# A change to a kernel

A Trainium2 kernel in raw Bass. Each change is traced through the code before it is run; then its result is given, and at the end why.

## The inputs

From the reference program:

~~~python
D_MODEL = 1024
BATCH = 1
SEQ = 1024
DEPTH = 1
DEC_BATCH = 1
DEC_SEQ = 32
PAST_LEN = 512
CHUNK = 64
N_META = 16
Q_BLOCK = 128
META_PAD = Q_BLOCK - N_META
RET_HEADS = 4
RET_QK_DIM = D_MODEL // 8
RET_V_DIM = D_MODEL // 4
RET_QK_W = RET_HEADS * RET_QK_DIM
RET_V_W = RET_HEADS * RET_V_DIM
FOX_HEADS = 8
FOX_DIM = D_MODEL // 8
FOX_W = FOX_HEADS * FOX_DIM
D_FF = 4 * D_MODEL
ROPE_BASE = 10000.0
EPS = 1e-6
NEG_INF = -1e30
IN_SIZES = (RET_QK_W, RET_QK_W, RET_V_W, RET_V_W, FOX_W, FOX_W, FOX_W, FOX_HEADS, D_MODEL, D_MODEL)
IN_W = 2 * RET_QK_W + 2 * RET_V_W + 3 * FOX_W + FOX_HEADS + 2 * D_MODEL
kernel_name = "hybrid_retention_fox_stream_step"
_drawn_inputs = setup_inputs
def setup_inputs(seed: int = 0) -> dict:
    key = jax.random.key(seed)
    ks = jax.random.split(key, 20)
    nrm = jax.random.normal
    x_prompt = nrm(ks[0], (BATCH, SEQ, D_MODEL), jnp.float32)
    x_sample = nrm(ks[1], (DEC_BATCH, DEC_SEQ, D_MODEL), jnp.float32)
    state_ret = 0.3 * nrm(ks[2], (DEPTH, DEC_BATCH, RET_HEADS, RET_QK_DIM, RET_V_DIM), jnp.float32)
    cache_fox_k = nrm(ks[3], (DEPTH, DEC_BATCH, PAST_LEN, FOX_HEADS, FOX_DIM), jnp.float32)
    cache_fox_v = nrm(ks[4], (DEPTH, DEC_BATCH, PAST_LEN, FOX_HEADS, FOX_DIM), jnp.float32)
    b_forget = jnp.linspace(1.0, 5.0, FOX_HEADS, dtype=jnp.float32)[None, :] + 0.1 * nrm(ks[5], (DEPTH, FOX_HEADS), jnp.float32)
    cache_fox_logf = jax.nn.log_sigmoid(
        b_forget[:, None, None, :] + 0.5 * nrm(ks[6], (DEPTH, DEC_BATCH, PAST_LEN, FOX_HEADS), jnp.float32))
    meta_tokens = nrm(ks[7], (N_META, D_MODEL), jnp.float32)
    norm1_g = 1.0 + 0.02 * nrm(ks[8], (DEPTH, D_MODEL), jnp.float32)
    w_in = nrm(ks[9], (DEPTH, D_MODEL, IN_W), jnp.float32) * D_MODEL ** -0.5
    q_norm_g = 1.0 + 0.02 * nrm(ks[10], (DEPTH, FOX_DIM), jnp.float32)
    k_norm_g = 1.0 + 0.02 * nrm(ks[11], (DEPTH, FOX_DIM), jnp.float32)
    ret_gn_g = 1.0 + 0.02 * nrm(ks[12], (DEPTH, RET_V_W), jnp.float32)
    w_ret_out = nrm(ks[13], (DEPTH, RET_V_W, D_MODEL), jnp.float32) * RET_V_W ** -0.5
    w_fox_out = nrm(ks[14], (DEPTH, FOX_W, D_MODEL), jnp.float32) * FOX_W ** -0.5
    w_o = nrm(ks[15], (DEPTH, D_MODEL, D_MODEL), jnp.float32) * D_MODEL ** -0.5
    norm2_g = 1.0 + 0.02 * nrm(ks[16], (DEPTH, D_MODEL), jnp.float32)
    w_ff1 = nrm(ks[17], (DEPTH, D_MODEL, D_FF), jnp.float32) * D_MODEL ** -0.5
    w_ff2 = nrm(ks[18], (DEPTH, D_FF, D_MODEL), jnp.float32) * D_FF ** -0.5
    return {"x_prompt": x_prompt, "x_sample": x_sample, "state_ret": state_ret,
            "cache_fox_k": cache_fox_k, "cache_fox_v": cache_fox_v, "cache_fox_logf": cache_fox_logf,
            "meta_tokens": meta_tokens, "norm1_g": norm1_g, "w_in": w_in, "b_forget": b_forget,
            "q_norm_g": q_norm_g, "k_norm_g": k_norm_g, "ret_gn_g": ret_gn_g,
            "w_ret_out": w_ret_out, "w_fox_out": w_fox_out, "w_o": w_o, "norm2_g": norm2_g,
            "w_ff1": w_ff1, "w_ff2": w_ff2}
def setup_inputs(seed=0):
    import zlib
    import numpy as np
    out = dict(_drawn_inputs(seed))
    spreads = {}
    factors = {'q_norm_g': 186.898, 'ret_gn_g': 22.17, 'norm2_g': 9.279}
    for name, (base, spread) in spreads.items():
        noise = np.random.default_rng([zlib.crc32(name.encode()), seed]).standard_normal(out[name].shape)
        drawn = base * np.exp(spread * noise) if base else spread * noise
        out[name] = __import__('jax').numpy.asarray(drawn.astype(out[name].dtype))
    for name, factor in factors.items():
        out[name] = (out[name] * factor).astype(out[name].dtype)
    return out
~~~

## The kernel

This version passes the check below. Parts that the changes do not touch are left out, as marked.

~~~python
from contextlib import ExitStack
import concourse.bass as bass
from concourse import mybir
F32 = mybir.dt.float32
F32R = mybir.dt.float32r
ALU = mybir.AluOpType
ACT = mybir.ActivationFunctionType
AX = mybir.AxisListType
P = 128
D = 1024
KC = D // P
SEQ = 1024
NT = SEQ // P
NS = 32
NM = 16
NPAST = 512
# ... lines 17 to 23 stand in the diff
RV = 256
EPS = 1e-6
SCALE = float(P) ** -0.5
NEG = -1e30
W_RQ, W_RV, W_RG, W_FQ, W_FK, W_FV, W_FF, W_GA, W_GB = 0, 1024, 2048, 3072, 4096, 5120, 6144, 6152, 7176
UNIT = 1024
NB = 2
MB = 6
def hybrid_step(nc, x_prompt, x_sample, state_ret, cache_k, cache_v, cache_logf, meta, norm1_g, w_in,
# ... lines 33 to 36 left out
    def sb(name, shape, dt=F32, stack=ctx):
        return stack.enter_context(nc.sbuf_tensor(name, shape, dt))
    def sem(name):
        return ctx.enter_context(nc.semaphore(name))
    def wait(eng, s, value):
        if not isinstance(value, int) or value > 0:
            eng.wait_ge(s, value)
# ... lines 44 to 49 left out
    win = w_in.rearrange("l (k p) n -> p (l k) n", p=P)
# ... lines 51 to 59 left out
    pk = p_k.rearrange("l b t h d -> (l b t) (h d)")
    pv = p_v.rearrange("l b t h d -> (l b t) (h d)")
    plf = p_logf.rearrange("l b t h -> (l b t) h")
    sk = s_k.rearrange("l b t h d -> (l b t) (h d)")
    sv = s_v.rearrange("l b t h d -> (l b t) (h d)")
    slf = s_logf.rearrange("l b t h -> (l b t) h")
    def dram(name, shape, dt=F32):
        return nc.dram_tensor(name, shape, dt, kind="Internal").ap()
    pq = dram("q_rows", (NM + SEQ, D))
    sq = dram("q_rows_sample", (NS, D))
    prv = dram("rv_rows", (NM + SEQ, D))
    srv = dram("rv_rows_sample", (NS, D))
    rot = dram("rotated", (8, P, TALL))
    gates = dram("gates", (3 * KC, P, TOUT))
# ... lines 74 to 87 stand in the diff
    mx = sb("neg_max", [P, 2])
    lsum = sb("row_sum", [P, 2])
    linv = sb("row_sum_inv", [P, 2])
    bfT = sb("b_forget_col", [FH, 1])
# ... lines 92 to 104 stand in the diff
        ("probs", [P, 2, SEQ + NM], F32), ("fqT", [P, TOUT], F32), ("probsT", [P, NT + 1, P], F32),
        ("fkcT", [P, NPAST], F32), ("rot_tmp", [P, 2, 2, 360], F32), ("fkT", [P, SEQ + NM + NS], F32),
        ("fq_rows", [P, NT, P], F32), ("few_rows", [P, P], F32), ("fk_rows", [P, NT, P], F32),
        ("fk_rows_c", [P, NC, P], F32),
        ("negc_rows", [P, SEQ + NM + NPAST + NS], F32), ("fv_rows", [P, NT, P], F32), ("fv_rows_m", [P, P], F32), ("fv_rows_s", [P, P], F32),
        ("fv_rows_c", [P, NC, P], F32),
        ("fox_stage", [P, TOUT], F32), ("ret_loads", [P, 3848], F32), ("negc_masked", [P, TOUT], F32)])
    (_, mT, state, sTd, kd, qg, rvrow, rvm, rvs, yraw, bns, rgT, _, s0s, rqT, rkT, dec) = arena([
        ("stage_kept", [P, 2, TALL], F32), ("merged_T", [P, KC, TOUT], F32), ("ret_state", [P, RV], F32),
        ("scores_T", [P, 2, P], F32), ("k_decayed", [P, 2, P], F32), ("q_decayed", [P, 2, P], F32),
        ("rv_rows_sb", [P, NT, RV], F32), ("rv_rows_m", [NM, RV], F32), ("rv_rows_s", [NS, RV], F32),
        ("y_raw", [P, NQ, RV], F32), ("bn_stats", [P, NQ, 8], F32), ("ret_gate_T", [P, 2, TOUT], F32),
        ("attention_end", [P, 312], F32), ("sample_state", [P, RV], F32), ("rqT", [P, TALL], F32),
        ("rkT", [P, TALL], F32), ("decay", [P, 264], F32)])
    _, _, _, araw0, _, araw1 = arena([
        ("stage_kept2", [P, 2, TALL], F32), ("merged_T_kept", [P, KC, TOUT], F32), ("ret_state_kept", [P, RV], F32),
        ("ret_out_back0", [P, 3, TOUT], F32), ("x_again_kept", [P, 5216], F32), ("ret_out_back1", [P, 3, TOUT], F32)])
    _, _, yT, xrow, ssq, mtmp = arena([
# ... lines 123 to 125 left out
    _, rt, _, hsq = arena([("to_roots", [P, 19040], F32), ("roots", [P, 6, 352], F32), ("sums_kept", [P, TOUT], F32),
                           ("h_squares", [P, 2, 352], F32)])
    _, yout = arena([("to_y_rows", [P, 19040], F32), ("y_rows", [P, 2, D], F32)])
# ... lines 129 to 131 left out
    pt = ctx.enter_context(nc.psum_tensor("ps_turn", [P, 2, 512], F32))
    with ExitStack() as narrow:
        pd = narrow.enter_context(nc.psum_tensor("ps_dense", [P, NB, 512], F32))
        ps = narrow.enter_context(nc.psum_tensor("ps_scores", [P, 3 * 512], F32))
        po = narrow.enter_context(nc.psum_tensor("ps_out", [P, 512], F32))
    pm = ctx.enter_context(nc.psum_tensor("ps_mlp", [P, MB, 512], F32))
# ... lines 138 to 143 stand in the diff
    pad_ok = sem("pad_zeroed")
    x_in = [sem(f"x_landed{i}") for i in range(NQ)]
    dch = sem("dve_chain")
    a_ssq = sem("ssq_ready")
    a_root = sem("root_ready")
# ... lines 149 to 151 left out
    a_hi = sem("act_hi_ready")
    a_lo = sem("act_lo_ready")
    T3 = [(0, 358), (358, 358), (716, 356)]
    O3 = [(0, 352), (352, 352), (704, 352)]
    class At:
        def __init__(self, first, step=0, i=None):
            self.first, self.step, self.i = first, step, i
        def __add__(self, k):
            return At(self.first + k, self.step, self.i)
        def __sub__(self, k):
            return self + (-k)
        def mod(self, m):
            assert self.i is None or self.step % m == 0
            return self.first % m
        def times(self, m, plus=0):
            return At(self.first * m + plus, self.step * m, self.i).v
# ... lines 168 to 177 stand in the diff
    U_WO, N_WO = U_RET + 8, N_RET + 24
    U_MLP, N_MLP = U_WO + 8, N_WO + 24
# ... lines 180 to 183 left out
    ST_STRIP = 48
    ST_TURN = ST_STRIP * STRIPS
    ST_GB = ST_TURN + 64 * FH
    ST_RET = ST_GB + 16 * 8
    def wide(n):
# ... lines 189 to 196 stand in the diff
        sp.dma_start(raw[:, u.mod(2), :].rearrange("p (k m) -> p k m", k=k), src).then_inc(w_in_s[u.mod(2)], 16)
# ... lines 198 to 213 stand in the diff
            lhs, rhs = ((b, hi), (a, lo), (a, hi))[x % 3]
            mm = nc.tensor.matmul(bank(n)[:, 0:w], lhs[:, k, m0:m0 + P], rhs[:, k, c:c + w],
                                  start=(x == 0), stop=(x == 3 * kc - 1))
        if part == parts - 1:
# ... lines 218 to 232 stand in the diff
        chain[0] = chain[0] + 1
        dve.wait_ge(dch, chain[0].v)
    def root_end(dve, w, scale, chain, c0=0):
        v, r, rr, e, t, o = (stat[:, x, c0:c0 + w] for x in (1, 2, 3, 4, 6, 5))
        link(dve, nc.vector.reciprocal(rr, r), chain)
        link(dve, nc.vector.tensor_tensor(e, rr, rr, ALU.mult), chain)
        link(dve, nc.vector.tensor_tensor(t, e, v, ALU.mult), chain)
        link(dve, nc.vector.tensor_scalar(e, t, -0.5, 1.5, ALU.mult, ALU.add), chain)
        link(dve, nc.vector.scalar_tensor_tensor(o, rr, scale, e, ALU.mult, ALU.mult), chain)
    def turn_rows_pe(pe, rows_ap, i, a_base, norm_base):
        pe.wait_ge(v_norm, norm_base + i + 1)
        for g in range(2):
            wait(pe, a_lo, a_base + max(2 * i + g - 1, 0))
            for c in range(4):
                mm = nc.tensor.transpose(pt[:, g, c * P:c * P + P],
# ... lines 248 to 253 left out
    def resplit_lo(dve, j, src, base):
        c, w = O3[j]
        for k in range(KC):
            dve.wait_ge(a_hi, base + KC * j + k + 1)
            nc.vector.tensor_tensor(xl[:, k, c:c + w], src[k][:, c:c + w], xh[:, k, c:c + w], ALU.subtract).then_inc(a_lo, 1)
        if j == 2:
            dve.wait_ge(a_lo, base + 3 * KC)
# ... lines 261 to 265 left out
    m_rows = [mT[:, k, :] for k in range(KC)]
# ... lines 267 to 281 stand in the diff
            out.append((-1, q, len(out) % 2))
# ... lines 283 to 301 left out
    NKEY = SEQ + NM
# ... lines 303 to 318 left out
    S_ROWS = slice(P - NS, P)
# ... lines 320 to 331 left out
    CH = [(TOUT, NM)] + [(i * P, P) for i in range(NT)] + [(SEQ, NS)]
# ... lines 333 to 336 left out
    RT_GROUPS.append((None, [(0, NT, P), (1, NT, P)]))
# ... lines 338 to 344 stand in the diff
    unit_v = sem("rotated_ready")
# ... lines 346 to 349 left out
    lf_st = sem("logf_stored")
# ... lines 351 to 353 left out
    s_read = sem("scores_read")
# ... lines 355 to 388 left out
    def _(sp):
        sp.dma_start(ident[:], c_ident).then_inc(const_in, 16)
        def load_xrows(i):
            sp.dma_start(xt[:, i, :], xp[i * P:(i + 1) * P, :]).then_inc(x_in[i], 16)
        for i in range(3):
            load_xrows(i)
        sp.dma_start(g1[:], norm1_g[0].partition_broadcast(P)).then_inc(const_in, 16)
        sp.dma_start(maskf[:], c_mask).then_inc(const_in, 16)
# ... lines 397 to 425 stand in the diff
                             (krow[:], pk[NM:, hc].rearrange("(i p) d -> p i d", p=P)), (mix[64:64 + NM, :], pk[0:NM, hc]),
                             (mix[32:32 + NS, :], sk[:, hc]), (kcrow[:], ck[:, hc].rearrange("(i p) d -> p i d", p=P))):
                sp.dma_start(dst, src).then_inc(ld_qk, 16)
        def load_v(h):
            hc = bass.ds(h.times(P), P)
            for dst, src in ((vrow[:], pv[NM:, hc].rearrange("(i p) d -> p i d", p=P)), (vmrow[0:NM, :], pv[0:NM, hc]),
                             (vsrow[0:NS, :], sv[:, hc]), (vcrow[:], cv[:, hc].rearrange("(i p) d -> p i d", p=P))):
                sp.dma_start(dst, src).then_inc(ld_v, 16)
            row = negc[bass.ds(h.v, 1), :].rearrange("a n -> (a n)")
            sp.dma_start(ncr[:], row.partition_broadcast(P)).then_inc(ld_n, 16)
# ... lines 436 to 448 stand in the diff
            turn_unit(h + 1, 0)
# ... lines 450 to 558 left out
        sp.wait_ge(lf_st, 64)
        sp.wait_ge(stored, ST_RET)
# ... lines 561 to 596 stand in the diff
            for b in range(2):
                h = At(b, 2, i)
                pool.wait_ge(unit_v, h.times(1, 1))
                pool.dma_start(row_of(rot, h), stage[:, b, :]).then_inc(stored, 16)
                pool.wait_ge(stored, h.times(64, ST_TURN + 16))
                pool.wait_ge(bank_free, h.times(9, N_TURN + 6))
                pool.dma_start(row_of(gates, h, 3, 0), stage[:, 1 - b, 0:TOUT]).then_inc(stored, 16)
                pool.wait_ge(stored, h.times(64, ST_TURN + 32))
                pool.wait_ge(o_read, h.times(9, O0 + 9))
                pool.dma_start(row_of(foxT, h), fst[:]).then_inc(stored, 16)
                pool.wait_ge(stored, h.times(64, ST_TURN + 48))
# ... lines 608 to 632 left out
        for half in range(2):
            with pool.Fori(0, 2) as i:
                ret_head(At(2 * half, 1, i), half == 0)
    @block.tensor
    def _(pe):
# ... lines 638 to 656 stand in the diff
                mm = nc.tensor.transpose(pt[0:FH, 0, c * P:c * P + P], crow[:, c, :], ident[:])
            mm.then_inc(t_done[0], 1)
            pe.wait_ge(lf_ok, 1)
            for i in range(NQ):
# ... lines 661 to 673 stand in the diff
            pe.wait_ge(t_read[bank], h.times(PER_BANK[bank], T_READ0[bank] + nth(g)))
            if j < 0:
                for src, c, n in turn_prologue(blocks)[0]:
                    mm = nc.tensor.transpose(pt[:, bank, c:c + n], src, ident[0:n, 0:n])
            else:
                for x, b in enumerate(blocks):
                    p = prob[:, j % 2, prob_col(j, b):prob_col(j, b) + P]
                    if j == NT:
                        mm = nc.tensor.matmul(pt[:, bank, x * NS:x * NS + NS], p, ident[:, S_ROWS], start=True, stop=True)
                    else:
                        mm = nc.tensor.transpose(pt[:, bank, x * P:x * P + P], p, ident[:])
# ... lines 685 to 874 left out
        def turn_y(i):
# ... lines 876 to 879 left out
            for g in range(2):
                wait(pe, (y_rd, y_ra)[g], i)
                for c in range(4):
                    mm = nc.tensor.transpose(pt[:, g, c * P:c * P + P], yT[:, 4 * g + c, t], ident[:])
# ... lines 884 to 899 left out
    def _(act):
        def square1(i):
            act.wait_ge(x_in[i], 16 if i < NT else 32)
            wait(act, a_ssq, i - 1)
            nc.scalar.activation(xsq[:, i % 2, :], xt[:, i, :], ACT.Square, accum_out=stat[:, 0, i:i + 1]).then_inc(a_ssq, 1)
# ... lines 905 to 933 stand in the diff
            act.wait_ge(e_done, 1)
            nc.scalar.activation(lfc[:, 1, :], lfc[:, 0, :], ACT.Ln, bias=1.0).then_inc(lf_e, 1)
        def logf_rows():
# ... lines 937 to 970 stand in the diff
            nc.scalar.activation(prob[m, j % 2, 0:n], prob[m, j % 2, 0:n], ACT.Exp, bias=mx[m, j % 2:j % 2 + 1],
                                 accum_out=lsum[m, j % 2:j % 2 + 1]).then_inc(e_done, 1)
        def reads(h, gs):
            for g in gs:
                if GROUPS[g][2] == 1:
                    act.wait_ge(t_done[1], h.times(PER_BANK[1], T_ATT[1] + nth(g) + 1))
                    read_group(lambda o, i_: nc.scalar.copy(o, i_), g).then_inc(t_read[1], 1)
        def turn_split(h, x):
            split_hi(act, At(U_TURN + 3 * h.first + x, 3 * h.step, h.i),
                     At(N_TURN + 9 * h.first + 3 * x - 6, 9 * h.step, h.i))
        with act.Fori(0, FH // 2) as i:
            for b in range(2):
                h = At(b, 2, i)
                reads(h, range(6))
# ... lines 985 to 991 left out
        def open_gate(x, i=None, step=0):
            act.wait_ge(g_in[x % 2], At(16 * (x // 2 + 1), 8 * step, i).v)
# ... lines 994 to 1110 left out
    def _(dve):
        ch = [At(0)]
        dve.wait_ge(const_in, 48)
        def norm1_batch(b):
# ... lines 1115 to 1117 left out
            dve.wait_ge(a_root, b + 1)
            root_end(dve, 3, 1.0, ch, 3 * b)
        def norm_row(i, src, dst, gain, t_base):
# ... lines 1121 to 1123 left out
            nc.vector.scalar_tensor_tensor(dst[:, i % 2, :], src[:, i, :], stat[:, 5, i:i + 1], gain[:],
                                           ALU.mult, ALU.mult).then_inc(v_norm, 1)
        def forget_read(j):
            c, w = T3[j]
# ... lines 1128 to 1156 stand in the diff
            dve.wait_ge(small_in, 80)
            dve.wait_ge(lf_e, 1)
            link(dve, nc.vector.memset(lfc[:, 0, :], 1.0), ch)
            nc.vector.scalar_tensor_tensor(lf[:], lf[:], 0.0, lfc[:, 1, :], ALU.min, ALU.subtract).then_inc(lf_ok, 1)
# ... lines 1161 to 1163 left out
            nc.vector.tensor_copy(cst[:, NKEY:NKEY + NPAST], pt[0:FH, 0, :]).then_inc(t_read[0], 1)
            dve.wait_ge(t_read[0], 1)
            nc.vector.tensor_tensor_scan(cst[:, 0:NM], one[:, 0:NM], lf[:, TOUT:TALL], 0.0, ALU.mult, ALU.add).then_inc(o_read, 1)
            dve.wait_ge(o_read, 1)
# ... lines 1168 to 1199 stand in the diff
                dve.wait_ge(t_done[1], NQ + 1)
                dve.wait_ge(a_ssq, NQ)
# ... lines 1202 to 1218 stand in the diff
                dve.wait_ge(ld_n, h.times(16, 16))
                blocks = [P, NT, P]
                nc.vector.tensor_tensor(ncm[:, 0:SEQ].rearrange("p (b w) -> p b w", w=P),
                                        ncr[:, NM:NKEY].rearrange("p (b w) -> p b w", w=P),
# ... lines 1223 to 1251 left out
        def turn_read(h, t):
# ... lines 1253 to 1260 left out
            if x:
                nc.vector.tensor_copy(stage[:, slot, c:c + w], z).then_inc(bank_free, 1)
# ... lines 1263 to 1265 left out
            nc.vector.tensor_tensor(tmp[0:64, 1, 0:w], z[64:P], sinT[64:P, c:c + w], ALU.mult)
            nc.vector.tensor_tensor(tmp[64:P, 1, 0:w], z[0:64], sinT[0:64, c:c + w], ALU.mult).then_inc(bank_free, 1)
            dve.wait_ge(bank_free, (n + 1).v)
            ins = nc.vector.tensor_tensor(stage[:, slot, c:c + w], tmp[:, 0, 0:w], tmp[:, 1, 0:w], ALU.add)
            if j == 2:
                ins.then_inc(unit_v, 1)
        c0 = ch[0]
        with dve.Fori(0, FH // 2) as i:
            for b in range(2):
                h = At(b, 2, i)
                ch[0] = At(c0.first + 10 * b, 20, i)
                reads(h, range(3))
# ... lines 1278 to 1296 left out
        ch[0] = At(c0.first + 10 * FH)
# ... lines 1298 to 1331 left out
        def ret_head(r, fox):
# ... lines 1333 to 1361 left out
            ret_bd(r, NCH - 1)
# ... lines 1363 to 1369 stand in the diff
                m = P if i < NT else NS
                ins = nc.vector.tensor_scalar(yraw[0:m, i, :], yraw[0:m, i, :], bns[0:m, i, 6:7], stat[0:m, 5, i:i + 1],
                                              ALU.subtract, ALU.mult)
            ins.then_inc(r_n, 1)
# ... lines 1374 to 1376 left out
            for q, (e, tiles) in enumerate(RT_GROUPS):
                dve.wait_ge(r_t, r.times(5, q + 1))
                gain = lambda ee: gnT[:, bass.ds(r.times(2, ee), 1)]
                if e is not None:
                    t0 = tiles[0][1] * P
                    ins = nc.vector.scalar_tensor_tensor(rgT[:, e, t0:t0 + 512], pt[:, q % 2, :], gain(e),
                                                         rgT[:, e, t0:t0 + 512], ALU.mult, ALU.mult)
                else:
                    for ee in range(2):
                        ins = nc.vector.scalar_tensor_tensor(rgT[:, ee, SEQ:TOUT], pt[:, q % 2, P * ee:P * ee + NS],
# ... lines 1387 to 1543 left out
    cos, sin = np.cos(ang).astype(f).T, np.sin(ang).astype(f).T
    cosT = np.concatenate([cos, cos], 0)
    sinT = np.concatenate([sin, -sin], 0)
# ... lines 1547 to 1576 left out
~~~

## The check

Each version is built for the chip and then run in the instruction-level simulator with its race detector on. The run must end, and the outputs must be finite and agree with the reference within bounds. A version can fail by a data race, a semaphore race, a deadlock, NaN or inf, wrong values, a read of memory that it has not written, or a refusal by the build. The simulator fills memory that was never written with NaN and refuses most reads of bytes that still belong to an earlier tile.

## Change 1, to the kernel above

~~~diff
--- before.py
+++ after.py
@@ -17,7 +17,6 @@
 NC = NPAST // P
 TOUT = SEQ + NS
 TALL = TOUT + NM
-TPAD = (NT + 1) * P
 NQ = NT + 1
 FH = 8
 RH = 4
@@ -74,14 +73,14 @@
     negc = dram("neg_cumsum", (FH, SEQ + NM + NPAST + NS))
     foxT = dram("fox_out_T", (KC, P, TOUT))
     retT = dram("ret_out_T", (KC, P, TOUT))
-    xh = sb("act_hi", [P, KC, TPAD], F32R)
-    xl = sb("act_lo", [P, KC, TPAD], F32R)
+    xh = sb("act_hi", [P, KC, TALL], F32R)
+    xl = sb("act_lo", [P, KC, TALL], F32R)
     raw = sb("w_raw", [P, 2, UNIT])
     wh = sb("w_hi", [P, 4, UNIT], F32R)
     wl = sb("w_lo", [P, 4, UNIT], F32R)
     ident = sb("ident", [P, P])
     maskf = sb("mask", [P, P])
-    stat = sb("stat", [P, 8, 18])
+    stat = sb("stat", [P, 8, 36])
     gnT = sb("gn_gain", [P, KC])
     g2T = sb("norm2_gain", [P, KC])
     ones = sb("ones", [P, P])
@@ -92,13 +91,15 @@
     def arena(sizes):
         with ExitStack() as s:
             return [sb(n, shape, dt, s) for n, shape, dt in sizes]
-    xt, xn, g1, xsq = arena([("x_rows", [P, NQ, D], F32), ("xn_rows", [P, 2, D], F32), ("norm1_bc", [P, D], F32), ("x_squares", [P, 2, D], F32)])
-    lfc, cosT, sinT, gq, gk, cst, crow, lfr, ncum, _, junk, lf, _, rows = arena([
-        ("lf_tmp", [FH, 2, TALL], F32), ("cos", [P, TALL], F32), ("sin", [P, TALL], F32),
-        ("gq_bc", [P, P], F32), ("gk_bc", [P, P], F32), ("cumsum", [FH, TALL + NPAST], F32),
-        ("cache_lf_rows", [P, NC, FH], F32), ("logf_rows", [P, NQ, FH], F32),
-        ("neg_cumsum_sb", [FH, SEQ + NM + NPAST + NS], F32), ("norm1_end", [P, 6520], F32),
-        ("row_squares", [P, 18, P], F32), ("logf_T", [FH, TALL], F32), ("values_end", [P, 208], F32), ("strip_rows", [P, 2, NQ, 256], F32)])
+    xsq, xn, _, xt, g1 = arena([("x_squares", [P, 2, D], F32), ("xn_rows", [P, 2, D], F32), ("rows_even_first", [P, 7208], F32),
+                                ("x_rows", [P, NQ, D], F32), ("norm1_bc", [P, D], F32)])
+    wxh, _, cosT, sinT, rows0, wxl, gq, gk, crow, lfr, _, lfc, cst, junk, lf, _, rows1, xq = arena([
+        ("w_hi_more", [P, 2, UNIT], F32R), ("stage_end", [P, 96], F32), ("cos", [P, TALL], F32), ("sin", [P, TALL], F32),
+        ("rows_even", [P, NQ, 512], F32), ("w_lo_more", [P, 2, UNIT], F32R), ("gq_bc", [P, P], F32), ("gk_bc", [P, P], F32),
+        ("cache_lf_rows", [P, NC, FH], F32), ("logf_rows", [P, NQ, FH], F32), ("to_loads", [P, 296], F32),
+        ("lf_tmp", [FH, 2, TALL], F32), ("cumsum", [FH, SEQ + NM + NPAST + NS], F32), ("row_squares", [P, 2, 4, P], F32),
+        ("logf_T", [FH, TALL], F32), ("loads_end", [P, 240], F32), ("rows_odd", [P, NQ, 512], F32), ("x_last", [P, KC, P], F32R)])
+    rows = (rows0, rows1)
     (stage, _, _, prob, qT, pT, kcT, rtmp, kT, qrow, mix, krow, kcrow, ncr, vrow, vmrow, vsrow, vcrow,
      fst, _, ncm) = arena([
         ("stage", [P, 2, TALL], F32), ("cos_kept", [P, TALL], F32), ("sin_kept", [P, TALL], F32),
@@ -138,6 +139,7 @@
     w_in_s = [sem(f"w_landed{i}") for i in range(2)]
     w_hi_s = sem("w_hi_ready")
     w_lo_s = sem("w_lo_ready")
+    w_free = sem("strip_weights_used")
     mm_done = sem("dense_done")
     bank_free = sem("dense_read")
     const_in = sem("const_landed")
@@ -168,10 +170,10 @@
         @property
         def v(self):
             return self.first if self.i is None else self.i * self.step + self.first
-    STRIPS = 16
-    U_FF, N_FF = 2, NQ
+    STRIPS = 8
+    U_FF, N_FF = 4, NQ
     U_STRIP, N_STRIP = 1, 3
-    U_TURN, N_TURN = U_STRIP + 2 * STRIPS, N_STRIP + NQ * STRIPS
+    U_TURN, N_TURN = U_STRIP + 4 * STRIPS, N_STRIP + NQ * STRIPS
     U_GB, N_GB = U_TURN + 3 * FH, N_TURN + 9 * FH
     U_FOX, N_FOX = U_GB + 8, N_GB + 24
     U_RET, N_RET = U_FOX + 8, N_FOX + 24
@@ -189,8 +191,18 @@
         return n.first >= N_WO
     def bank(n):
         return pm[:, (n - N_WO + NB).mod(MB)] if wide(n) else pd[:, n.mod(NB)]
+    def strip_unit(s, j):
+        return At(U_STRIP + 4 * s + j if s else j)
+    def strip_n(s):
+        return N_STRIP + NQ * s if s else 0
     def ring(u):
-        return 1 + (u.first - U_TURN) % 3 if U_TURN <= u.first < U_GB else u.mod(4)
+        if u.first < U_TURN:
+            return (0, 2, 3, 1, 4, 5)[u.first % 6]
+        return 1 + (u.first - U_TURN) % 3 if u.first < U_GB else u.mod(4)
+    def slot_hi(x):
+        return wh[:, x, :] if x < 4 else wxh[:, x - 4, :]
+    def slot_lo(x):
+        return wl[:, x, :] if x < 4 else wxl[:, x - 4, :]
     def load_unit(sp, u, src):
         wait(sp, w_lo_s, (u - 1).v)
         k = src.shape[1]
@@ -198,16 +210,20 @@
     def split_hi(act, u, n):
         act.wait_ge(w_in_s[u.mod(2)], At(u.first // 2, u.step // 2, u.i).times(16, 16))
         wait(act, mm_done, n.v)
-        nc.scalar.copy(wh[:, ring(u), :], raw[:, u.mod(2), :]).then_inc(w_hi_s, 1)
+        nc.scalar.copy(slot_hi(ring(u)), raw[:, u.mod(2), :]).then_inc(w_hi_s, 1)
+    def split_hi_early(act, u, uses):
+        act.wait_ge(w_in_s[u.mod(2)], u.first // 2 * 16 + 16)
+        act.wait_ge(w_free, uses)
+        nc.scalar.copy(slot_hi(ring(u)), raw[:, u.mod(2), :]).then_inc(w_hi_s, 1)
     def split_lo(dve, u):
         dve.wait_ge(w_hi_s, (u + 1).v)
-        nc.vector.tensor_tensor(wl[:, ring(u), :], raw[:, u.mod(2), :], wh[:, ring(u), :],
+        nc.vector.tensor_tensor(slot_lo(ring(u)), raw[:, u.mod(2), :], slot_hi(ring(u)),
                                 ALU.subtract).then_inc(w_lo_s, 1)
     def turned_piece(pe, n, us, c, w, part, hi=xh, lo=xl, kc=KC, m0=0, parts=3):
         if part == 0:
             wait(pe, bank_free, (n - ((MB if wide(n) else NB) - 1)).v)
         width = UNIT // kc
-        a, b = (x[:, us, :].rearrange("p (k m) -> p k m", m=width) for x in (wh, wl))
+        a, b = (x.rearrange("p (k m) -> p k m", m=width) for x in (slot_hi(us), slot_lo(us)))
         each = 3 * kc // parts
         for x in range(part * each, (part + 1) * each):
             k = x // 3
@@ -218,15 +234,21 @@
             mm.then_inc(mm_done, 1)
     def turned_step(pe, n, us, c, w, **kw):
         turned_piece(pe, n, us, c, w, 0, parts=1, **kw)
-    def strip_step(pe, n, u, i):
-        wait(pe, bank_free, (n - 1).v)
+    def strip_step(pe, s, i):
+        n = At(strip_n(s) + i)
+        wait(pe, bank_free, n.first - 1)
+        out = pd[:, n.mod(NB), :]
         for k in range(KC):
-            us = (u + k // 4).mod(4)
-            a, b = (x[:, us, 256 * (k % 4):256 * (k % 4) + 256] for x in (wh, wl))
+            u = strip_unit(s, k // 2)
+            if i == 0 and k % 2 == 0:
+                pe.wait_ge(w_lo_s, u.first + 1)
+            a, b = (x(ring(u))[:, 512 * (k % 2):512 * (k % 2) + 512] for x in (slot_hi, slot_lo))
             t = slice(i * P, i * P + P)
-            for q, (lhs, rhs) in enumerate(((xh, b), (xl, a), (xh, a))):
-                mm = nc.tensor.matmul(pd[:, n.mod(NB), 0:256], lhs[:, k, t], rhs,
-                                      start=(k == 0 and q == 0), stop=(k == KC - 1 and q == 2))
+            pairs = ((xq[:, k, :], b), (xq[:, k, :], a)) if i == NT else ((xh[:, k, t], b), (xl[:, k, t], a), (xh[:, k, t], a))
+            for q, (lhs, rhs) in enumerate(pairs):
+                mm = nc.tensor.matmul(out, lhs, rhs, start=(k == 0 and q == 0), stop=(k == KC - 1 and q == len(pairs) - 1))
+            if i == NT and k in (1, 3, 5):
+                mm.then_inc(w_free, 1)
         mm.then_inc(mm_done, 1)
     def link(dve, ins, chain):
         ins.then_inc(dch, 1)
@@ -267,15 +289,26 @@
     ret_rows = [(araw0, araw1)[k // 3][:, k % 3, :] for k in range(6)] + [rgT[:, e, :] for e in range(2)]
     def act_cols(x, i, g):
         return x[:, 4 * g:4 * g + 4, i * P:i * P + P]
+    LAST = NS + NM
     def turn_rows_act(act, i, t_base):
         for g in range(2):
             act.wait_ge(t_done[g], t_base[g] + i + 1)
-            nc.scalar.copy(act_cols(xh, i, g), pt[:, g, :].rearrange("p (c t) -> p c t", c=4)).then_inc(a_hi, 1)
+            z = pt[:, g, :].rearrange("p (c t) -> p c t", c=4)
+            if i < NT:
+                nc.scalar.copy(act_cols(xh, i, g), z).then_inc(a_hi, 1)
+                continue
+            nc.scalar.copy(xh[:, 4 * g:4 * g + 4, SEQ:], z[:, :, 0:LAST])
+            nc.scalar.copy(xq[:, 4 * g:4 * g + 4, 0:64], z[:, :, 0:64]).then_inc(a_hi, 1)
     def turn_rows_dve(dve, i, h_base):
         for g in range(2):
             dve.wait_ge(a_hi, h_base + 2 * i + g + 1)
-            nc.vector.tensor_tensor(act_cols(xl, i, g), pt[:, g, :].rearrange("p (c t) -> p c t", c=4),
-                                    act_cols(xh, i, g), ALU.subtract).then_inc(a_lo, 1)
+            z = pt[:, g, :].rearrange("p (c t) -> p c t", c=4)
+            if i < NT:
+                nc.vector.tensor_tensor(act_cols(xl, i, g), z, act_cols(xh, i, g), ALU.subtract).then_inc(a_lo, 1)
+                continue
+            ks = slice(4 * g, 4 * g + 4)
+            nc.vector.tensor_tensor(xl[:, ks, SEQ:], z[:, :, 0:LAST], xh[:, ks, SEQ:], ALU.subtract)
+            nc.vector.tensor_tensor(xq[:, ks, 64:P], z[:, :, 0:64], xq[:, ks, 0:64], ALU.subtract).then_inc(a_lo, 1)
     def att_groups():
         out = []
         for q in range(6):
@@ -338,7 +371,7 @@
     bf_in = sem("b_forget_landed")
     small_in = sem("small_landed")
     ms_ok = sem("mean_square_ready")
-    ssq2 = sem("strip_ssq")
+    sq_s = sem("strip_squares")
     ssq_v = sem("strip_mean_square")
     strip_ok = sem("strip_ready")
     stored = sem("stored")
@@ -397,29 +430,26 @@
         for i in range(3, 6):
             load_xrows(i)
         for j in range(2):
-            load_unit(sp, At(j), win[:, 4 * j:4 * j + 4, W_FQ:W_FQ + 256])
+            load_unit(sp, At(j), win[:, 2 * j:2 * j + 2, W_FQ:W_FQ + 512])
         for i in range(6, NT):
             load_xrows(i)
         sp.wait_ge(pad_ok, 1)
         sp.dma_start(xt[0:NS, NT, :], xs).then_inc(x_in[NT], 16)
         sp.dma_start(xt[NS:NS + NM, NT, :], meta).then_inc(x_in[NT], 16)
         cols = [W_FQ, W_FK, W_FV, W_RV]
-        def strip_units(u, c):
-            for j in range(2):
-                load_unit(sp, u + j, win[:, 4 * j:4 * j + 4, c])
+        def strip_units(s, js=range(4)):
+            c = cols[s // 2] + 512 * (s % 2)
+            for j in js:
+                load_unit(sp, strip_unit(s, j), win[:, 2 * j:2 * j + 2, c:c + 512])
+        strip_units(0, (2, 3))
         load_unit(sp, At(U_FF), win[:, :, W_FF:W_FF + P])
         sp.dma_start(bfT[:], b_forget.rearrange("a h -> h a")).then_inc(bf_in, 16)
-        strip_units(At(U_STRIP + 2), slice(W_FQ + 256, W_FQ + 512))
         sp.wait_ge(a_lo, A_NORM1)
         for dst, src in ((crow[:], clf.rearrange("(c p) h -> p c h", p=P)), (gq[:], q_norm_g[0].partition_broadcast(P)),
                          (gk[:], k_norm_g[0].partition_broadcast(P)), (cosT[:], c_cos), (sinT[:], c_sin)):
             sp.dma_start(dst, src).then_inc(small_in, 16)
-        for s in range(2, 4):
-            strip_units(At(U_STRIP + 2 * s), slice(W_FQ + 256 * s, W_FQ + 256 * s + 256))
-        for kind in range(1, 4):
-            with sp.Fori(0, 2) as i:
-                for s in range(2):
-                    strip_units(At(U_STRIP + 8 * kind + 2 * s, 4, i), bass.ds(i * 512 + (cols[kind] + 256 * s), 256))
+        for s in range(1, STRIPS):
+            strip_units(s)
         def load_qk(h):
             hc = bass.ds(h.times(P), P)
             for dst, src in ((qrow[:], pq[NM:, hc].rearrange("(i p) d -> p i d", p=P)), (mix[0:NS, :], sq[:, hc]),
@@ -436,13 +466,13 @@
         def turn_unit(h, q):
             load_unit(sp, At(U_TURN + 3 * h.first + q, 3 * h.step, h.i),
                       win[:, :, bass.ds(h.times(P, (W_RQ, W_RG, W_GA)[q]), P)])
-        sp.wait_ge(stored, 8 * ST_STRIP)
+        sp.wait_ge(stored, 4 * ST_STRIP)
         sp.wait_ge(lf_st, 64)
         sp.wait_ge(few_ok, 1)
         load_qk(At(0))
         turn_unit(At(0), 0)
         turn_unit(At(0), 1)
-        sp.wait_ge(stored, 12 * ST_STRIP)
+        sp.wait_ge(stored, 6 * ST_STRIP)
         load_v(At(0))
         turn_unit(At(0), 2)
         def next_head(h):
@@ -561,36 +591,33 @@
         sp.wait_ge(r_sto, RH * 64)
     @block.gpsimd
     def _(pool):
+        nc.gpsimd.memset(stat[:, 0, :], 1.0)
         nc.gpsimd.memset(xt[:, NT, :], 0.0).then_inc(pad_ok, 1)
         nc.gpsimd.memset(ones[:], 1.0).then_inc(ones_ok, 1)
-        def store_strip(s, prompt, sample, c, normed, n=None):
+        def store_strip(s, prompt, sample, normed):
+            c = slice(512 * (s % 2), 512 * (s % 2) + 512)
             if normed:
-                pool.wait_ge(strip_ok, (s + 1).v)
+                pool.wait_ge(strip_ok, s + 1)
             else:
-                pool.wait_ge(bank_free, (n + NQ).v)
-            src = rows[:, s.mod(2)]
+                pool.wait_ge(bank_free, strip_n(s) + NQ)
+            src = rows[s % 2]
             pool.dma_start(prompt[NM:, c].rearrange("(i p) d -> p i d", p=P), src[:, 0:NT, :]).then_inc(stored, 16)
-            pool.wait_ge(stored, s.times(ST_STRIP, 16))
+            pool.wait_ge(stored, ST_STRIP * s + 16)
             pool.dma_start(sample[:, c], src[0:NS, NT, :]).then_inc(stored, 16)
-            pool.dma_start(prompt[0:NM, c], src[NS:NS + NM, NT, :]).then_inc(stored, 16)
-            pool.wait_ge(stored, s.times(ST_STRIP, ST_STRIP))
+            pool.dma_start(prompt[0:NM, c], src[NS:LAST, NT, :]).then_inc(stored, 16)
+            pool.wait_ge(stored, ST_STRIP * s + ST_STRIP)
         def store_logf():
             pool.wait_ge(s_read, 1)
-            pool.dma_start(negc, ncum[:]).then_inc(lf_st, 16)
+            pool.dma_start(negc, cst[:]).then_inc(lf_st, 16)
             pool.wait_ge(lf_r, 1)
             pool.dma_start(plf[NM:, :].rearrange("(i p) h -> p i h", p=P), lfr[:, 0:NT, :]).then_inc(lf_st, 16)
             pool.dma_start(slf, lfr[0:NS, NT, :]).then_inc(lf_st, 16)
             pool.dma_start(plf[0:NM, :], lfr[NS:NS + NM, NT, :]).then_inc(lf_st, 16)
             pool.wait_ge(lf_st, 64)
-        for s in range(4):
-            store_strip(At(s), pq, sq, slice(256 * s, 256 * s + 256), True)
+        for s in range(STRIPS):
+            store_strip(s, *((pq, sq), (pk, sk), (pv, sv), (prv, srv))[s // 2], s < 4)
             if s == 0:
                 store_logf()
-        for kind, (p_rows, s_rows) in ((1, (pk, sk)), (2, (pv, sv)), (3, (prv, srv))):
-            with pool.Fori(0, 2) as i:
-                for s in range(2):
-                    store_strip(At(4 * kind + s, 2, i), p_rows, s_rows, bass.ds(i * 512 + 256 * s, 256), kind == 1,
-                                At(N_STRIP + NQ * (4 * kind + s), 2 * NQ, i))
         def row_of(x, h, m=1, k=0):
             return x[bass.ds(h.times(m, k), 1)].rearrange("a p n -> (a p) n")
         with pool.Fori(0, FH // 2) as i:
@@ -638,19 +665,14 @@
         pe.wait_ge(const_in, 48)
         for i in range(4):
             turn_rows_pe(pe, xn, i, 0, 0)
-        pe.wait_ge(w_lo_s, 2)
         for i in range(NQ):
             if i + 4 < NQ:
                 turn_rows_pe(pe, xn, i + 4, 0, 0)
             pe.wait_ge(a_lo, 2 * i + 2)
-            strip_step(pe, At(i), At(0), i)
+            strip_step(pe, 0, i)
         pe.wait_ge(w_lo_s, U_FF + 1)
         for j, (c, w) in enumerate(T3):
-            turned_step(pe, At(N_FF + j), U_FF % 4, c, w)
-        def strip(u, n):
-            pe.wait_ge(w_lo_s, (u + 2).v)
-            for i in range(NQ):
-                strip_step(pe, n + i, u, i)
+            turned_step(pe, At(N_FF + j), ring(At(U_FF)), c, w)
         def logf_turns():
             pe.wait_ge(small_in, 80)
             for c in range(NC):
@@ -661,13 +683,11 @@
                 w = P if i < NT else NS + NM
                 mm = nc.tensor.transpose(pt[0:w, 1, FH * i:FH * i + FH], lf[:, i * P:i * P + w], ident[0:FH, 0:FH])
             mm.then_inc(t_done[1], 1)
-        for s in range(1, 4):
-            strip(At(U_STRIP + 2 * s), At(N_STRIP + NQ * s))
+        for s in range(1, STRIPS):
+            for i in range(NQ):
+                strip_step(pe, s, i)
             if s == 1:
                 logf_turns()
-        for kind in range(1, 4):
-            for s in range(4):
-                strip(At(U_STRIP + 8 * kind + 2 * s), At(N_STRIP + NQ * (4 * kind + s)))
         T_READ0 = (1, 1)
         def tgroup(h, g):
             j, blocks, bank = GROUPS[g]
@@ -905,29 +925,45 @@
         def root1(b):
             act.wait_ge(ms_ok, b + 1)
             nc.scalar.activation(stat[:, 2, 3 * b:3 * b + 3], stat[:, 1, 3 * b:3 * b + 3], ACT.Sqrt).then_inc(a_root, 1)
+        def head_squares(s, tiles):
+            for i in tiles:
+                m = P if i < NT else LAST
+                act.wait_ge(bank_free, strip_n(s) + i + 1)
+                wait(act, sq_s, NQ * s + i - 1)
+                for e in range(4):
+                    ins = nc.scalar.activation(junk[0:m, i % 2, e, :], rows[s % 2][0:m, i, e * P:e * P + P], ACT.Square,
+                                               accum_out=stat[0:m, 0, 4 * i + e:4 * i + e + 1])
+                ins.then_inc(sq_s, 1)
+        act.wait_ge(pad_ok, 1)
         for i in range(3):
             square1(i)
         root1(0)
         square1(3)
         turn_rows_act(act, 0, (0, 0))
+        for j in range(2):
+            split_hi(act, At(j), At(0))
         square1(4)
         turn_rows_act(act, 1, (0, 0))
         square1(5)
         root1(1)
-        square1(6)
+        split_hi(act, At(2), At(0))
         turn_rows_act(act, 2, (0, 0))
-        split_hi(act, At(0), At(0))
-        split_hi(act, At(1), At(0))
-        square1(7)
+        split_hi(act, At(3), At(0))
         turn_rows_act(act, 3, (0, 0))
-        square1(8)
-        turn_rows_act(act, 4, (0, 0))
+        for i in range(6, NQ):
+            square1(i)
         root1(2)
-        for i in range(5, NQ):
+        for i in range(4, NQ):
             turn_rows_act(act, i, (0, 0))
+        act.wait_ge(a_ssq, NQ)
         split_hi(act, At(U_FF), At(0))
-        split_hi(act, At(U_STRIP + 2), At(0))
-        split_hi(act, At(U_STRIP + 3), At(N_FF))
+        head_squares(0, range(0, 4))
+        split_hi(act, strip_unit(1, 0), At(0))
+        head_squares(0, range(4, NT))
+        for j in (1, 2):
+            split_hi_early(act, strip_unit(1, j), j)
+        split_hi(act, strip_unit(1, 3), At(NQ))
+        head_squares(0, range(NT, NQ))
         def log_gates():
             act.wait_ge(lf_raw, 1)
             nc.scalar.activation(lfc[:, 0, :], lfc[:, 1, :], ACT.Exp, scale=-1.0).then_inc(e_done, 1)
@@ -937,34 +973,30 @@
             act.wait_ge(t_done[1], NQ + 1)
             nc.scalar.copy(lfr[:, 0:NT, :], pt[:, 1, 0:NT * FH].rearrange("p (i h) -> p i h", h=FH)).then_inc(t_read[1], 1)
             nc.scalar.copy(lfr[0:NS + NM, NT, :], pt[0:NS + NM, 1, NT * FH:NQ * FH]).then_inc(lf_r, 1)
-        def strip(s, root, squares):
-            u, n = At(U_STRIP + 2 * s.first, 2 * s.step, s.i), At(N_STRIP + NQ * s.first, NQ * s.step, s.i)
-            for j in range(2):
-                split_hi(act, u + 2 + j, n)
-            if root:
-                act.wait_ge(ssq_v, s.v)
+        def strip(s):
+            squares = s < 4
+            if s + 1 < STRIPS:
+                for j in range(2):
+                    split_hi(act, strip_unit(s + 1, j), At(strip_n(s)))
+            else:
+                split_hi(act, At(U_TURN), At(strip_n(s)))
+            if s <= 4:
+                act.wait_ge(ssq_v, s)
                 nc.scalar.activation(stat[:, 2, :], stat[:, 1, :], ACT.Sqrt).then_inc(a_root, 1)
             if squares:
-                head_squares(s, n)
-        def head_squares(s, n):
-            for i in range(NQ):
-                act.wait_ge(bank_free, (n + i + 1).v)
-                for e in range(2):
-                    ins = nc.scalar.activation(junk[:, 2 * i + e, :], rows[:, s.mod(2), i, e * P:e * P + P], ACT.Square,
-                                               accum_out=stat[:, 0, 2 * i + e:2 * i + e + 1])
-            ins.then_inc(ssq2, 1)
-        head_squares(At(0), At(0))
+                head_squares(s, range(0, NT - 1))
+            if s + 1 < STRIPS:
+                for j in (2, 3):
+                    split_hi_early(act, strip_unit(s + 1, j), 3 * s + j - 1)
+            else:
+                split_hi_early(act, At(U_TURN + 1), 3 * s + 3)
+            if squares:
+                head_squares(s, range(NT - 1, NQ))
         log_gates()
-        strip(At(1), True, True)
+        strip(1)
         logf_rows()
-        with act.Fori(0, 3) as i:
-            for s in range(2):
-                strip(At(2 + s, 2, i), True, True)
-        strip(At(8), True, False)
-        strip(At(9), False, False)
-        with act.Fori(0, 3) as i:
-            for s in range(2):
-                strip(At(10 + s, 2, i), False, False)
+        for s in range(2, STRIPS):
+            strip(s)
         def exps(h, j):
             act.wait_ge(m_done, h.times(9, j + 1))
             m, n = att_shape(j)
@@ -1128,29 +1160,42 @@
             dve.wait_ge(bf_in, 16)
             dve.wait_ge(mm_done, N_FF + j + 1)
             nc.vector.tensor_scalar(lf[:, c:c + w], pd[0:FH, (N_FF + j) % NB, 0:w], bfT[:, 0:1], None, ALU.add).then_inc(bank_free, 1)
-        def strip_read(s, n, i):
-            dve.wait_ge(mm_done, (n + i + 1).v)
-            nc.vector.tensor_copy(rows[:, s.mod(2), i, :], pd[:, (n + i).mod(NB), 0:256]).then_inc(bank_free, 1)
+        def strip_read(s, i):
+            n = strip_n(s) + i
+            dve.wait_ge(mm_done, n + 1)
+            z, r = pd[:, n % NB, :], rows[s % 2]
+            if i < NT:
+                nc.vector.tensor_copy(r[:, i, :], z).then_inc(bank_free, 1)
+                return
+            link(dve, nc.vector.tensor_copy(r[0:LAST, i, :], z[64:64 + LAST]), ch)
+            nc.vector.tensor_tensor(r[0:LAST, i, :], r[0:LAST, i, :], z[0:LAST], ALU.add).then_inc(bank_free, 1)
         for i in range(NQ):
             if i % 3 == 0:
                 norm1_batch(i // 3)
             norm_row(i, xt, xn, g1, (0, 0))
             if i:
                 turn_rows_dve(dve, i - 1, 0)
-            if i == 3:
+            if i == 1:
                 split_lo(dve, At(0))
                 split_lo(dve, At(1))
-            if i >= 5:
-                strip_read(At(0), At(0), i - 5)
+            if i in (2, 3):
+                split_lo(dve, At(i))
+            if i >= 6:
+                strip_read(0, i - 6)
         turn_rows_dve(dve, NQ - 1, 0)
-        for i in range(4, NQ):
-            strip_read(At(0), At(0), i)
-            if i in (6, 7):
-                split_lo(dve, At(i - 4))
-        forget_read(0)
-        split_lo(dve, At(U_STRIP + 3))
-        forget_read(1)
-        forget_read(2)
+        for i in range(3, NQ):
+            strip_read(0, i)
+            if i == 3:
+                dve.wait_ge(a_ssq, NQ)
+                split_lo(dve, At(U_FF))
+            if i == 4:
+                split_lo(dve, strip_unit(1, 0))
+            if i == 7:
+                for j in (1, 2):
+                    split_lo(dve, strip_unit(1, j))
+        split_lo(dve, strip_unit(1, 3))
+        for j in range(3):
+            forget_read(j)
         dve.wait_ge(bank_free, N_FF + 3)
         nc.vector.scalar_tensor_tensor(lfc[:, 1, :], lf[:], -1.0, lf[:], ALU.mult, ALU.max).then_inc(lf_raw, 1)
         def logf_rest():
@@ -1168,32 +1213,42 @@
             link(dve, nc.vector.tensor_tensor_scan(cst[:, NM:NKEY], one[:, 0:SEQ], lf[:, 0:SEQ], cst[:, NM - 1:NM], ALU.mult, ALU.add), ch)
             link(dve, nc.vector.tensor_tensor_scan(cst[:, NKEY:NKEY + NPAST], one[:, 0:NPAST], cst[:, NKEY:NKEY + NPAST], 0.0, ALU.mult, ALU.add), ch)
             link(dve, nc.vector.tensor_tensor_scan(cst[:, NKEY + NPAST:], one[:, 0:NS], lf[:, SEQ:TOUT], cst[:, NKEY + NPAST - 1:NKEY + NPAST], ALU.mult, ALU.add), ch)
-            nc.vector.tensor_scalar(ncum[:], cst[:], -1.0, None, ALU.mult).then_inc(s_read, 1)
-        def strip(s, gain=None, scale=None):
-            u, n = At(U_STRIP + 2 * s.first, 2 * s.step, s.i), At(N_STRIP + NQ * s.first, NQ * s.step, s.i)
+            nc.vector.tensor_scalar(cst[:], cst[:], -1.0, None, ALU.mult).then_inc(s_read, 1)
+        def strip(s):
+            gain, scale = ((gq, SCALE), (gk, 1.0))[s > 2] if s <= 4 else (None, None)
             for i in range(NQ):
-                if i == 0:
-                    wait(dve, stored, s.times(ST_STRIP, -ST_STRIP) if s.i is not None or s.first > 1 else 0)
-                strip_read(s, n, i)
-                if i in (4, 5):
-                    split_lo(dve, u + (i - 2))
+                if i == 0 and s > 1:
+                    dve.wait_ge(stored, ST_STRIP * (s - 1))
+                if i == NQ - 1:
+                    if s + 1 < STRIPS:
+                        for j in (2, 3):
+                            split_lo(dve, strip_unit(s + 1, j))
+                    else:
+                        split_lo(dve, At(U_TURN + 1))
+                strip_read(s, i)
+                if i in (5, 6):
+                    if s + 1 < STRIPS:
+                        split_lo(dve, strip_unit(s + 1, i - 5))
+                    elif i == 5:
+                        split_lo(dve, At(U_TURN))
                 if gain is None:
                     continue
                 if i == 0:
-                    dve.wait_ge(ssq2, s.v)
+                    dve.wait_ge(sq_s, NQ * s)
                     nc.vector.tensor_scalar(stat[:, 1, :], stat[:, 0, :], 1.0 / P, EPS, ALU.mult, ALU.add).then_inc(ssq_v, 1)
                 if i == 1:
-                    dve.wait_ge(a_root, (s + 3).v)
-                    root_end(dve, 18, scale, ch)
+                    dve.wait_ge(a_root, s + 3)
+                    root_end(dve, 36, scale, ch)
                 if 1 <= i <= 3:
                     for x in range(3 * i - 3, 3 * i):
-                        for e in range(2):
-                            r = rows[:, 1 - s.mod(2), x, e * P:e * P + P]
-                            ins = nc.vector.scalar_tensor_tensor(r, r, stat[:, 5, 2 * x + e:2 * x + e + 1], gain[:], ALU.mult, ALU.mult)
+                        m = P if x < NT else LAST
+                        for e in range(4):
+                            r = rows[1 - s % 2][0:m, x, e * P:e * P + P]
+                            ins = nc.vector.scalar_tensor_tensor(r, r, stat[0:m, 5, 4 * x + e:4 * x + e + 1], gain[0:m], ALU.mult, ALU.mult)
                 if i == 3:
                     ins.then_inc(strip_ok, 1)
-        for s in range(1, 5):
-            strip(At(s), gq, SCALE)
+        for s in range(1, STRIPS):
+            strip(s)
             if s == 1:
                 logf_rest()
             if s == 2:
@@ -1202,17 +1257,6 @@
                 for tile in (mix, vmrow, vsrow):
                     ins = nc.vector.memset(tile[:], 0.0)
                 ins.then_inc(few_ok, 1)
-        c0 = ch[0]
-        with dve.Fori(0, 2) as i:
-            ch[0] = At(c0.first, 10, i)
-            for s in range(2):
-                strip(At(5 + s, 2, i), gk, 1.0)
-            assert ch[0].first == c0.first + 10
-        ch[0] = At(c0.first + 20)
-        strip(At(9))
-        with dve.Fori(0, 3) as i:
-            for s in range(2):
-                strip(At(10 + s, 2, i))
         def maxes(h, j):
             m, n = att_shape(j)
             if j == 0:
@@ -1363,7 +1407,7 @@
             read(6)
             nc.vector.tensor_scalar(stat[:, 1, 0:NQ], bns[:, :, 7], 1.0, EPS, ALU.mult, ALU.add).then_inc(r_v, 1)
             split(4)
-            dve.wait_ge(a_root, r.times(1, 12))
+            dve.wait_ge(a_root, r.times(1, 8))
             root_end(dve, NQ, 1.0, ch)
             read(7)
             for i in range(NQ):
~~~

### Trace

1. The diff, hunk by hunk.
 - Constants: `TPAD` goes; `xh`/`xl` shrink from 1152 to `TALL`=1072 columns; `stat` grows to 36 columns.
 - Arenas: x_rows arena reordered; second arena gains `wxh`, `wxl`, `rows0`, `rows1`, `xq`; `ncum` goes; `cst` grows; `junk` becomes [P,2,4,P].
 - Semaphores: `w_free` new, `ssq2` becomes `sq_s`.
 - Strips: 8 of 512 columns, four units each; ring of six slots below `U_TURN`.
 - `strip_step`: banks 512 wide; the last tile uses `xq` (hi in columns 0..63, lo in 64..127).
 - sync, gpsimd, scalar and vector loops are unrolled; the ret_head wait on `a_root` goes from +12 to +8.

2. Unit numbering. `strip_unit(0,j)`=0..3, `U_FF`=4, `strip_unit(1,j)`=5..8, `strip_unit(7,j)`=29..32, `U_TURN`=33. The loads run At(0), At(1), units 2, 3, then 4, then 5 to 32, then 33: consecutive. `load_unit` waits `w_lo_s >= u-1`, so raw slot u%2 is free. Scalar split order: 0,1,2,3,4,5,6,7,8, then strip(1) 9,10,11,12, up to strip(7) with 33 and 34. Vector order: 0,1,2,3,4,5,(6,7),8, then strip(1): 9 and 10 at i=5,6 and 11, 12 at i=8. Consistent. `U_TURN` parity changes from 33 (1+32) to 33 (1+32): unchanged. `N_TURN` changes from 3+144 to 3+72=75; parity stays odd, 147 against 75, so bank parity holds.

3. Ring slots: table (0,2,3,1,4,5). Units 0..5 take 0,2,3,1,4,5. Unit 6 takes 0, 7 takes 2, 8 takes 3, 9 takes 1, 10 takes 4, 11 takes 5. Who used them? Unit 6 overwrites unit 0, released by `w_free`>=1 (strip 0, i==8, k==1: unit 0 done). Unit 7 overwrites unit 1, `w_free`>=2. Unit 8 overwrites unit 2, k==5 would give 3, but `split_hi(…,At(NQ))` waits 9 dense, all of strip 0. Unit 9 overwrites unit 3: `strip_n(1)`=12, so `mm_done`>=12 covers. Unit 10 overwrites unit 4 (FF): done at 12. Unit 11 overwrites unit 5 = strip 1 j=0: `w_free` >= 3*1+2-1=4, the fourth increment, strip 1 k==1. Unit 12 overwrites 6: 5. Correct. Unit 13 overwrites 7, strip 1 j=2: `strip_n(2)`=21, all of strip 1. In general s: `strip_unit(s+1,2)`=4s+7 overwrites 4s+1=strip s j=0. Holds. End: `U_TURN`=33 takes ring 1; slot 1 holds units 3,9,15,21,27 (unit%6==3). Unit 27 is strip 6 j=2; wait is `strip_n(7)`=66, all of strip 6. Unit 34 takes ring 2; slot 2 holds unit%6==1: 31, strip 7 j=2. The wait is `w_free`>=3*7+3=24: strip 7's third increment, k==5, unit 31 done. Unit 35 takes ring 3, holding unit 32 (32%6==2, slot 3), strip 7 j=3; it is split by `turn_split` at N_TURN+9h+3x-6 = 75+6-6=75, all dense. Good.

4. Is a `w_free` increment ordered with earlier matmuls? Matmuls complete in program order on TensorE, by the Trainium skill's TensorE page; the increment rides on the last matmul of that k. k==1 is the second half of unit j=0. Good. The waits are monotone.

5. Do split waits deadlock? The scalar queue in the prologue: `split_hi` 0,1 needs raw loaded. Vector: split_lo(0),(1) at i==1, after norm_row 1 and turn_rows_dve(0). turn_rows_dve(0) needs scalar turn_rows_act(0), then splits 0,1. Scalar then square1(4), turn 1 (needs PE turn of row 1, v_norm 2: issued before). Vector i=2: norm_row(2), turn_dve(1), split_lo(2). Scalar: root1(1) needs ms_ok 2, issued by vector norm1_batch(1) at i=3, after split_lo(2). But scalar `split_hi(2)` comes after root1(1)! Vector i==2: `split_lo(dve, At(2))` waits `w_hi_s>=3`, which needs scalar past root1(1).

6. Test of that cycle. Scalar order: square1(5); root1(1); split_hi(At(2)). root1(1): `act.wait_ge(ms_ok, 2)`. ms_ok is raised within `norm1_batch(b)`; lines 1115 to 1117 are left out, but the root wait `dve.wait_ge(a_root, b + 1)` and `root_end` follow, so the increment belongs to batch b. Vector calls `norm1_batch(i // 3)` at i%3==0, hence batch 1 at i=3. At i=2 vector executes, in order, norm_row(2), turn_rows_dve(1), split_lo(At(2)): `dve.wait_ge(w_hi_s, 3)`. The third `w_hi_s` comes from `split_hi(act, At(2), At(0))`, after root1(1). Scalar waits for ms_ok 2, which vector raises only after that wait. ms_ok could be raised elsewhere only if batch 0 raised it twice; root1(0) waits ms_ok>=1. In that case batch 0 would itself have to run ahead of its data: squares 3 to 5 are batch 1's inputs. The wait closes a cycle: scalar holds at root1(1) for vector, vector holds at split_lo(2) for scalar.

7. Could the order differ from the reading? Vector and ScalarE queues are strict FIFO, as the Trainium skill's TensorE page states, and in raw Bass the semaphore waits sit in program order. In the unchanged kernel the two split_lo calls stood at i==3, after `norm1_batch(1)`, so this wait is new. The TensorE, sync and pool engines supply neither `w_hi_s` nor a printed `ms_ok`. The printed gpsimd block opens with memsets and has no `ms_ok`.

8. Other places, briefly. Last tile: `xq` columns 0..63 hold hi and 64..127 lo, so `z[0:48]` is hi·w and `z[64:112]` lo·w; the sum includes one extra lo·lo-type term, harmless. `z[64:64+LAST]` crosses from partition 64 to 111, written to partitions 0..47: a one-input copy, then an add with one PSUM and one SBUF input, both starting at 0. Legal. Columns 48..63 of `z` are rows 48..63 of the padded x row, zeroed by pad_ok's memset.

9. `stat[:, 0, :]` is memset to 1.0 and scalar now waits `pad_ok`, which the later pool memset raises; GpSimd completion order of two memsets over the same cores' partitions is in order per core. Rows 48..127 of the last tile's columns stay finite. This closes.

10. `a_root` counts: 3 for norm1, then one for each of strips 1 to 4, giving 7; `r.times(1, 8)` is the next. Formerly 3+8=11, then 12. Consistent. `ssq_v` waits s and vector raises it once per strip for s<=4. `sq_s` reaches 9 per strip, and vector waits 9*s. These close.

11. Weighing: the prologue cycle between scalar's root1(1) and vector's split_lo(At(2)) holds on every schedule, before the first strip is stored. No race or space fault was found ahead of it; the arena total cannot be formed from the printed lines. The forecast is that vector stops at `w_hi_s >= 3` and scalar at `ms_ok >= 2`, with the tensor engine and the DMA queues idle behind them.

Verdict before the run: it deadlocks (chance of passing: 4 in 100).

### Result

The version deadlocked.

~~~text
DeadlockException: Deadlock detected!
simulate(): machine quiescent with 19 timeline(s) still parked — deadlock:
  core 0 I-14426: parked on SemWait { wait: SyncWait { sync_type: semaphore, id: 130, ant_name: Some("mean_square_ready"), wait_mode: sem_ge_imm, wait_value: Some(2), wait_reg: None }, receive_overhead_ns: 8 }
  core 0 I-15734: parked on SemWait { wait: SyncWait { sync_type: semaphore, id: 102, ant_name: Some("w_hi_ready"), wait_mode: sem_ge_imm, wait_value: Some(3), wait_reg: None }, receive_overhead_ns: 7 }
[cut]
~~~

## Trying a fix

Step 6 found it: `mean_square_ready` at 2 is ScalarE's `root1(1)`, `w_hi_ready` at 3 is VectorE's `split_lo(At(2))`; the other waits are cut. `split_hi(At(2))` must precede `root1(1)`. Likewise `turn_rows_act(4)` must precede `root1(2)`, since `turn_rows_dve(4)` runs before `norm1_batch(2)`.

~~~diff
--- before.py
+++ after.py
@@ -689,4 +689,5 @@
             if s == 1:
                 logf_turns()
+        pe.wait_ge(stored, 7 * ST_STRIP)
         T_READ0 = (1, 1)
         def tgroup(h, g):
@@ -946,6 +947,6 @@
         turn_rows_act(act, 1, (0, 0))
         square1(5)
+        split_hi(act, At(2), At(0))
         root1(1)
-        split_hi(act, At(2), At(0))
         turn_rows_act(act, 2, (0, 0))
         split_hi(act, At(3), At(0))
@@ -953,6 +954,7 @@
         for i in range(6, NQ):
             square1(i)
+        turn_rows_act(act, 4, (0, 0))
         root1(2)
-        for i in range(4, NQ):
+        for i in range(5, NQ):
             turn_rows_act(act, i, (0, 0))
         act.wait_ge(a_ssq, NQ)
~~~

Unit 2 needs only `w_lo_s` at 1, and row 4's turn only VectorE's pass i=4, so both cycles open. A hidden race is closed too: `rows_even` (columns 4288 to 8896) lies under `probs` and `fqT`, and no printed line orders strip 6's store before attention. The new TensorE wait does, and that store needs no later matmul. The left-out `fox_stage` waits over `rows_odd` remain the main risk. Chance of passing: 70 in 100.

The patched version passed the check.

The run tests the two reordered pairs and the added wait together; none was tried alone, and the patched version was not run on a chip. The fault is cured. That strip 6's store raced was read from the printed lines alone: left-out attention lines may already order it, and no run showed the race. The added wait holds every later TensorE instruction behind that store. In the forecast, "needs only `w_lo_s` at 1" is too narrow: `sp.wait_ge(pad_ok, 1)` also precedes that load.

## Why change 1 failed

The deciding rule is the code's own: an in-order engine cannot supply an increment from behind a wait that needs the waiting engine's later work. Before the change, `split_lo` for units 0 and 1 ran at `i == 3`, after `norm1_batch(1)`, and `turn_rows_act(act, 4, (0, 0))` preceded `root1(2)`. A chip would hang too: the Trainium skill's page on debugging hangs lists an unsatisfiable set of waits as a cause.

The trace in hindsight. The forecast was right, and steps 5 and 6 decided it. One aside proves false: step 1 says that `cst` grows, but `TALL + NPAST` and `SEQ + NM + NPAST + NS` are both 1584, so its size is unchanged; the forecast does not rest on it. Slot reuse, the `w_free` values (24 for unit 34) and the `a_root` count (3 + 4 = 7, then 8) recount correctly.

The trace missed the second cycle at `root1(2)`, because steps 5 to 7 stopped the prologue at the first. The doubt left by lines 1115 to 1117, which are left out, is settled by the message: `ms_ok` never reached 2. The trace also did not ask whether strip 6's store has ended before attention writes over `rows_even`.

The failing run did not test the last-tile findings of steps 8 and 9, but the patched version keeps those lines unchanged and passed.

To carry over. When a change moves a wait earlier or an increment later in an in-order queue, list the other engine's queue beside it and check that the increment is not behind a wait that only the waiting engine's later work satisfies; repeat for every such pair after the first cycle.
